# A change to a kernel

A Trainium2 kernel in Tile for eight cores. Each change is traced through the code before it is run; then its result is given, and at the end why.

## The inputs

From the reference program:

~~~python
D_MODEL = 2048
BATCH = 1
SEQ = 512
DEPTH = 2
SB_HEADS = 8
SB_HEAD_DIM = 128
SB_WIDTH = SB_HEADS * SB_HEAD_DIM
POOL_WINDOWS = (2, 4, 8, 16)
POOL_GROUPS = len(POOL_WINDOWS)
POOL_WIDTH = D_MODEL - SB_WIDTH
POOL_GROUP_DIM = POOL_WIDTH // POOL_GROUPS
MIX_WIDTH = SB_WIDTH + POOL_WIDTH
EVEN_IN = 4 * SB_WIDTH + 2 * POOL_WIDTH
BLOCK_Q = 128
RWKV_HEAD_DIM = 64
RWKV_HEADS = D_MODEL // RWKV_HEAD_DIM
DECAY_LORA = 96
ICLR_LORA = 96
GN_EPS = 64e-5
L2_EPS = 1e-12
LN_EPS = 1e-5
DEEPNORM_ALPHA = (2 * DEPTH) ** 0.25
DEEPNORM_BETA = (8 * DEPTH) ** -0.25
N_EVEN = (DEPTH + 1) // 2
N_ODD = DEPTH // 2
kernel_name = "hybrid_stickbreak_pool_rwkv7"
_drawn_inputs = setup_float32
def setup_float32(seed: int = 0) -> dict:
    key = jax.random.key(0)
    ks = list(jax.random.split(key, 32))
    f32 = jnp.float32
    def nrm(i, shape, scale):
        return scale * jax.random.normal(ks[i], shape, f32)
    def unif(i, shape, lo, hi):
        return jax.random.uniform(ks[i], shape, f32, lo, hi)
    D = D_MODEL
    H, N = RWKV_HEADS, RWKV_HEAD_DIM
    return {
        'x': nrm(0, (BATCH, SEQ, D), 1.0),
        'ev_w_in': nrm(1, (N_EVEN, D, EVEN_IN), D ** -0.5),
        'ev_w_pool': nrm(2, (N_EVEN, POOL_GROUPS, POOL_GROUP_DIM, POOL_GROUP_DIM), POOL_GROUP_DIM ** -0.5),
        'ev_pool_scale': 1.0 + nrm(3, (N_EVEN, POOL_WIDTH), 0.1),
        'ev_w_out': nrm(4, (N_EVEN, MIX_WIDTH, D), DEEPNORM_BETA * MIX_WIDTH ** -0.5),
        'od_mu': unif(5, (N_ODD, 6, D), 0.0, 1.0),
        'od_w_r': nrm(6, (N_ODD, D, D), D ** -0.5),
        'od_w_k': nrm(7, (N_ODD, D, D), D ** -0.5),
        'od_w_v': nrm(8, (N_ODD, D, D), D ** -0.5),
        'od_w_g': nrm(9, (N_ODD, D, D), D ** -0.5),
        'od_w0': unif(10, (N_ODD, D), -6.0, 1.0),
        'od_w1': nrm(11, (N_ODD, D, DECAY_LORA), D ** -0.5),
        'od_w2': nrm(12, (N_ODD, DECAY_LORA, D), 0.5 * DECAY_LORA ** -0.5),
        'od_a0': nrm(13, (N_ODD, D), 0.1),
        'od_a1': nrm(14, (N_ODD, D, ICLR_LORA), D ** -0.5),
        'od_a2': nrm(15, (N_ODD, ICLR_LORA, D), 0.5 * ICLR_LORA ** -0.5),
        'od_k_k': 0.85 + nrm(16, (N_ODD, D), 0.05),
        'od_k_a': 1.0 + nrm(17, (N_ODD, D), 0.05),
        'od_r_k': nrm(18, (N_ODD, H, N), 0.1),
        'od_gn_w': 1.0 + nrm(19, (N_ODD, D), 0.05),
        'od_gn_b': nrm(20, (N_ODD, D), 0.02),
        'od_w_o': nrm(21, (N_ODD, D, D), DEEPNORM_BETA * D ** -0.5),
        'ln_g': 1.0 + nrm(22, (DEPTH, D), 0.02),
        'ln_b': nrm(23, (DEPTH, D), 0.02),
    }
def setup_float32(seed=0):
    import zlib
    import numpy as np
    out = dict(_drawn_inputs(seed))
    spreads = {}
    factors = {'ev_pool_scale': 4.506,
     'od_w1': 8.0,
     'od_w2': 8.0,
     'od_a0': 8.0,
     'od_k_k': 38.881,
     'od_k_a': 6.398,
     'od_gn_w': 7.106,
     'od_gn_b': 26.939}
    for name, (base, spread) in spreads.items():
        noise = np.random.default_rng([zlib.crc32(name.encode()), seed]).standard_normal(out[name].shape)
        drawn = base * np.exp(spread * noise) if base else spread * noise
        out[name] = __import__('jax').numpy.asarray(drawn.astype(out[name].dtype))
    for name, factor in factors.items():
        out[name] = (out[name] * factor).astype(out[name].dtype)
    return out
def setup_inputs():
    return {k: jnp.asarray(v).astype(jnp.bfloat16) for k, v in setup_float32(0).items()}
~~~

## The kernel

This version passes the check below. Parts that the changes do not touch are left out, as marked.

~~~python
import math
from collections import deque
from contextlib import ExitStack
from concourse import mybir
import concourse.bass as bass
from concourse.libnrt import PhysicalAddress, get_dma_mask_from_physical, logical_to_physical_core_id
BF = mybir.dt.bfloat16
F32 = mybir.dt.float32
I32 = mybir.dt.int32
I16 = mybir.dt.int16
ACT = mybir.ActivationFunctionType
ALU = mybir.AluOpType
RG = [list(range(8))]
ALPHA = 4.0 ** 0.25
LN_EPS = 1e-5
GN_EPS = 64e-5
C0 = math.exp(-0.5) / 2.0
ds = bass.ds
CORES = ("core_a", "core_b", "hbm")
def input_shard_spec():
    spec = {
        "ev_w_pool": (None, ("core_a", "core_b"), None, "hbm"),
        "ev_pool_scale": (None, CORES),
        "ev_w_out": (None, None, CORES),
        "od_mu": (None, None, CORES),
        "od_w1": (None, CORES, None),
        "od_a1": (None, CORES, None),
        "od_w2": (None, None, CORES),
        "od_a2": (None, None, CORES),
        "od_r_k": (None, CORES, None),
    }
    for n in ("od_w_r", "od_w_k", "od_w_v", "od_w_g"):
        spec[n] = (None, None, CORES)
    for n in ("od_w0", "od_a0", "od_k_k", "od_k_a", "od_gn_w", "od_gn_b"):
        spec[n] = (None, CORES)
    return spec
def bc(ap, n):
    p, f = ap.shape
    return ap.unsqueeze(1).to_broadcast([p, n, f])
def kernel(tc, ins, outs):
    nc = tc.nc
    pid = nc.partition_id()
    V, S, G, T = nc.vector, nc.scalar, nc.gpsimd, nc.tensor
    with ExitStack() as es:
        cst = es.enter_context(tc.sbuf_pool(name="cst", bufs=1))
        ps = es.enter_context(tc.psum_pool(name="ps", bufs=1))
        def pt(dtype=F32, tag="ps", bufs=4):
            return ps.tile([128, 512] if dtype == F32 else [128, 1024], dtype, tag=tag, bufs=bufs, name="pst")
        def pj():
            return pt(F32, "pj", 4)
        def ag(o, i, stream):
            with tc.collective(replica_groups=RG, shared_outs=[o], sems=1, stream=stream) as cc:
                (r,) = cc.sems
                n = cc.remote_dma_broadcast_einops(o, i, remote_sem=r, repeat="R p f -> S p R f")
                cc.wait_inc(r, n, acquire=[o])
        def a2a(o, i, stream):
            with tc.collective(replica_groups=RG, shared_outs=[o], sems=1, stream=stream) as cc:
                (r,) = cc.sems
                n = cc.remote_dma_broadcast_einops(o, i, remote_sem=r, rearrange="R p S f -> S p R f")
                cc.wait_inc(r, n, acquire=[o])
        l0 = tc.sbuf_pool(name="l0", bufs=1)
        p0 = l0.__enter__()
        cnt = p0.tile([128, 16], F32, name="cnt")
        G.iota(cnt[:], pattern=[[1, 16]], base=1, channel_multiplier=0, allow_small_or_imprecise_dtypes=True)
        x = ins["x"][0]
        xr = cst.tile([128, 4, 2048], BF, tag="b0", name="xr")
        xview = x.rearrange("(a p) d -> p a d", p=128)
        win = ins["ev_w_in"][0].rearrange("(k p) n -> p k n", p=128)
        w4 = cst.tile([128, 4, 16, 128], BF, tag="b1", name="w4")
        wq, wk, wv, wga = [w4[:, i] for i in range(4)]
        wu = p0.tile([128, 16, 128], BF, name="wu")
        wgb = p0.tile([128, 16, 128], BF, name="wgb")
        grp = pid // 2
        def ldx(j):
            nc.sync.dma_start(out=xr[:, :, 512 * j:512 * j + 512], in_=xview[:, :, 512 * j:512 * j + 512])
        ldx(0)
        ldx(1)
        nc.sync.dma_start(out=wu[:], in_=win[:, :, ds(pid * 128 + 4096, 128)])
        ldx(2)
        ldx(3)
        nc.sync.dma_start(out=wq, in_=win[:, :, ds(pid * 128, 128)])
        nc.sync.dma_start(out=wk, in_=win[:, :, ds(pid * 128 + 1024, 128)])
        wpool = p0.tile([128, 2, 128], BF, name="wpool")
        nc.sync.dma_start(out=wpool[:], in_=ins["ev_w_pool"][0][0].rearrange("(i p) d -> p i d", p=128))
        nc.sync.dma_start(out=wv, in_=win[:, :, ds(pid * 128 + 2048, 128)])
        prow = cst.tile([32, 128], BF, name="prow")
        V.memset(prow[:], 0.0)
        rows = {}
        nrow = [0]
        def prm(name, src, n):
            rows[name] = nrow[0]
            nc.sync.dma_start(out=prow[nrow[0]:nrow[0] + n, :], in_=src)
            nrow[0] += n
        prm("mu", ins["od_mu"][0].rearrange("m (a f) -> (m a) f", a=2), 12)
        for nm in ["od_w0", "od_a0", "od_k_k", "od_k_a", "od_gn_w", "od_gn_b"]:
            prm(nm, ins[nm][:, :].rearrange("o (a f) -> (o a) f", a=2), 2)
        prm("od_r_k", ins["od_r_k"][0].flatten().rearrange("(a f) -> a f", a=2), 2)
        prm("g0", ins["ln_g"][0:1, ds(pid * 256, 256)].rearrange("o (a f) -> (o a) f", a=2), 2)
        prm("b0", ins["ln_b"][0:1, ds(pid * 256, 256)].rearrange("o (a f) -> (o a) f", a=2), 2)
        prm("ps", ins["ev_pool_scale"][0:1, :], 1)
        ident = cst.tile([128, 128], BF, name="ident")
        onesb = cst.tile([128, 128], BF, name="onesb")
        nones = cst.tile([128, 128], BF, name="nones")
        ntri = cst.tile([128, 128], BF, name="ntri")
        V.memset(onesb[:], 1.0)
        V.memset(nones[:], -1.0)
        G.affine_select(out=ident[:], in_=onesb[:], pattern=[[-1, 128]], compare_op=ALU.is_equal, fill=0.0, base=0, channel_multiplier=1)
        G.affine_select(out=ntri[:], in_=nones[:], pattern=[[-1, 128]], compare_op=ALU.is_ge, fill=0.0, base=0, channel_multiplier=1)
        xo = cst.tile([128, 4, 256], BF, name="xo")
        wl = {}
        def ldw(eng, nm, tag=None):
            wl[nm] = cst.tile([128, 16, 256], BF, tag=tag or "t_" + nm, name="t_" + nm)
            eng.dma_start(out=wl[nm][:], in_=ins[nm][0].rearrange("(k p) n -> p k n", p=128))
        tab = p0.tile([128, 8, 4], F32, name="tab")
        V.memset(tab[:], 0.0)
# ... lines 116 to 119 left out
        gsel = p0.tile([128, 4], F32, name="gsel")
        V.tensor_copy(gsel[:], tab[:, ds(pid, 1), :].rearrange("p a b -> p (a b)"))
        V.tensor_scalar(cnt[:], cnt[:], gsel[:, 3:4], None, ALU.min)
        V.reciprocal(cnt[:], cnt[:])
        rw = cnt[:, 15:16]
        xT = cst.tile([128, 16, 512], BF, tag="b2", name="xT")
        def trx(kt):
            pq = pt(BF)
            for a in range(4):
                T.transpose(pq[:, 128 * a:128 * a + 128], xr[:, a, 128 * kt:128 * kt + 128], ident[:])
            if kt % 2 == 0:
                V.tensor_copy(xT[:, kt, :], pq[:, 0:512])
            else:
                S.copy(xT[:, kt, :], pq[:, 0:512])
        def qk(o, w, r):
            for kt in r:
                T.matmul(o[:], w[:, kt, :], xT[:, kt, :], start=(kt == 0), stop=(kt == 15))
        uo = pj()
        for kt in range(8):
            trx(kt)
# ... lines 140 to 143 left out
        for kt in range(12, 16):
            trx(kt)
        qk(uo, wu, range(12, 16))
        ub = p0.tile([128, 512], BF, name="ub")
        um = p0.tile([128, 8, 512], BF, name="um")
        V.tensor_copy(ub[:], uo[:])
        scr = p0.tile([1, 8], BF, name="scr")
        with tc.manual_schedule(engines={mybir.EngineType.Pool, mybir.EngineType.SP}):
            ag(um[:], ub[:], "u")
            nc.sync.dma_start(out=scr[:], in_=um[0:1, 0, 0:8])
            nc.sync.dma_start(out=wgb[:], in_=win[:, :, ds(pid * 128 + 5120, 128)])
            nc.sync.dma_start(out=wga, in_=win[:, :, ds(pid * 128 + 3072, 128)])
            wout = cst.tile([128, 16, 256], BF, tag="wo", name="wout")
            nc.sync.dma_start(out=wout[:], in_=ins["ev_w_out"][0].rearrange("(k p) n -> p k n", p=128))
            w1 = cst.tile([128, 2, 2, 96], BF, name="w1")
            nc.sync.dma_start(out=w1[:, 0, :, :], in_=ins["od_w1"][0].rearrange("(a p) n -> p a n", p=128))
            nc.sync.dma_start(out=w1[:, 1, :, :], in_=ins["od_a1"][0].rearrange("(a p) n -> p a n", p=128))
            w2 = cst.tile([96, 2, 256], BF, name="w2")
            nc.sync.dma_start(out=w2[:, 0, :], in_=ins["od_w2"][0])
            nc.sync.dma_start(out=w2[:, 1, :], in_=ins["od_a2"][0])
            nc.sync.dma_start(out=xo[:], in_=xview[:, :, ds(pid * 256, 256)])
            ldw(nc.sync, "od_w_k")
            ldw(nc.sync, "od_w_v")
        def proj(w, c0=0):
            o = pj()
            for kt in range(16):
                T.matmul(o[:], w[:, kt, c0:c0 + 128], xT[:, kt, :], start=(kt == 0), stop=(kt == 15))
            return o
        oq = proj(wq)
        qT = p0.tile([128, 512], BF, name="qT")
        S.activation(qT[:], oq[:], ACT.Copy, scale=128.0 ** -0.5)
        ok = proj(wk)
        kT = p0.tile([128, 512], BF, name="kT")
        S.copy(kT[:], ok[:])
        mx = pj()
        for i in range(2):
            T.matmul(mx[:], wpool[:, i, :], um[:, ds(grp * 2 + i, 1), :], start=(i == 0), stop=(i == 1))
        vv = p0.tile([128, 4, 128], BF, name="vv")
        vt0 = p0.tile([128, 512], BF, name="vt0")
        o = proj(wv)
        S.copy(vt0[:], o[:])
        zp = []
        sp = p0.tile([128, 4, 512], BF, name="sp")
        for j in range(4):
            n = 512 - 128 * j
            z = pt()
            zp.append(z)
            T.matmul(z[:, 0:n], kT[:, 128 * j:128 * j + 128], qT[:, 128 * j:512], start=True, stop=False, skip_group_check=True)
            S.activation(sp[:, j, 128 * j:512], z[:, 0:n], ACT.Softplus)
            d = sp[:, j, 128 * j:128 * j + 128]
            G.affine_select(out=d, in_=d, pattern=[[1, 128]], compare_op=ALU.is_gt, fill=0.0, base=0, channel_multiplier=-1)
        mo = p0.tile([128, 2, 512], BF, name="mo")
        mixA = p0.tile([128, 2, 8, 256], BF, name="mixA")
        mixB = p0.tile([128, 8, 512], BF, name="mixB")
        sg = p0.tile([128, 2, 512], F32, name="sg")
        u = p0.tile([128, 512], F32, name="u")
        acc = p0.tile([128, 512], F32, name="accA")
        acc2 = p0.tile([128, 512], F32, name="accB")
        pooled = p0.tile([128, 512], F32, name="pooled")
        V.tensor_copy(u[:], mx[:])
        V.tensor_copy(acc[:, 0:1], u[:, 0:1])
        V.tensor_tensor(acc[:, 1:512], u[:, 1:512], u[:, 0:511], ALU.add)
        cur, nxt = acc, acc2
        for k in range(1, 4):
            sh = 2 ** k
            V.tensor_copy(nxt[:, 0:sh], cur[:, 0:sh])
            V.scalar_tensor_tensor(nxt[:, sh:512], cur[:, 0:512 - sh], gsel[:, k - 1:k], cur[:, sh:512], ALU.mult, ALU.add)
            cur, nxt = nxt, cur
        V.tensor_tensor(nxt[:, 0:16], cur[:, 0:16], cnt[:], ALU.mult)
        V.tensor_tensor(pooled[:, 0:16], nxt[:, 0:16], u[:, 0:16], ALU.subtract)
        V.scalar_tensor_tensor(pooled[:, 16:512], cur[:, 16:512], rw, u[:, 16:512], ALU.mult, ALU.subtract)
        pp = pt(BF)
        T.transpose(pp[:, 0:32], prow[:], ident[0:32, 0:32])
        par = cst.tile([128, 32], F32, name="par")
        V.tensor_copy(par[:], pp[:, 0:32])
        def pc(name, j=0):
            r = rows[name] + j
            return par[:, r:r + 1]
        def mu(m, j):
            return pc("mu", 2 * m + j)
        der = cst.tile([128, 32], F32, name="der")
        nder = [0]
        def derive(name, n, *args):
            k = nder[0]
            nder[0] += n
            r = rows[name]
            V.tensor_scalar(der[:, k:k + n], par[:, r:r + n], *args)
            return [der[:, k + i:k + i + 1] for i in range(n)]
        (psh,) = derive("ps", 1, 0.5, None, ALU.mult)
        gbp = proj(wgb)
        th2 = p0.tile([128, 512], F32, name="th2")
        S.activation(th2[:], gbp[:], ACT.Tanh, scale=0.5)
        V.scalar_tensor_tensor(sg[:, 1, :], th2[:], 1.0, gbp[:], ALU.add, ALU.mult)
        V.scalar_tensor_tensor(mo[:, 1, :], pooled[:], psh, sg[:, 1, :], ALU.mult, ALU.mult)
        with tc.manual_schedule(engines={mybir.EngineType.Pool}):
            ag(mixB[:], mo[:, 1, :], "b")
        pq = pt(BF)
        for a in range(4):
            T.transpose(pq[:, 128 * a:128 * a + 128], vt0[:, 128 * a:128 * a + 128], ident[:])
        S.copy(vv[:].rearrange("p a d -> p (a d)"), pq[:, 0:512])
        wt = p0.tile([128, 4, 512], BF, name="wt")
        for j in range(4):
            n = 512 - 128 * j
            z = zp[j]
            T.matmul(z[:, 0:n], ntri[:], sp[:, j, 128 * j:512], start=False, stop=(j == 3), skip_group_check=True)
            for j2 in range(j + 1, 4):
                T.matmul(z[:, 128 * (j2 - j):n], nones[:], sp[:, j2, 128 * j2:512], start=False, stop=(j2 == 3), skip_group_check=True)
            S.activation(wt[:, j, 128 * j:512], z[:, 0:n], ACT.Exp)
            d = wt[:, j, 128 * j:128 * j + 128]
            G.affine_select(out=d, in_=d, pattern=[[1, 128]], compare_op=ALU.is_gt, fill=0.0, base=0, channel_multiplier=-1)
        ga = [None, None]
        th = p0.tile([128, 512], F32, name="th")
        def gate(h):
            hs = slice(256 * h, 256 * h + 256)
            ga[h] = pj()
            for kt in range(16):
                T.matmul(ga[h][:, 0:256], wga[:, kt, :], xT[:, kt, hs], start=(kt == 0), stop=(kt == 15))
            S.activation(th[:, hs], ga[h][:, 0:256], ACT.Tanh, scale=0.5)
            V.scalar_tensor_tensor(sg[:, 0, hs], th[:, hs], 1.0, ga[h][:, 0:256], ALU.add, ALU.mult)
        def gated(h):
            hs = slice(256 * h, 256 * h + 256)
            V.scalar_tensor_tensor(mo[:, 0, hs], oa[:, hs], 0.5, sg[:, 0, hs], ALU.mult, ALU.mult)
        gate(0)
        oa = pj()
        for j in range(4):
            T.matmul(oa[:, 128 * j:512], vv[:, j, :], wt[:, j, 128 * j:512], start=(j == 0), stop=(j == 3), skip_group_check=True)
        gated(0)
        gate(1)
        gated(1)
        with tc.manual_schedule(engines={mybir.EngineType.Pool}):
            with tc.collective(replica_groups=RG, shared_outs=[mixA[:]], sems=2, stream="a") as cc:
                n = [cc.remote_dma_broadcast_einops(mixA[:, h], mo[:, 0, 256 * h:256 * h + 256], remote_sem=cc.sems[h], repeat="R p f -> S p R f") for h in range(2)]
                for h in range(2):
                    cc.wait_inc(cc.sems[h], n[h], acquire=[mixA[:, h]])
            ldw(G, "od_w_r")
        w0h = derive("od_w0", 2, 0.5, None, ALU.mult)
        a0h = derive("od_a0", 2, 0.5, None, ALU.mult)
        kah = derive("od_k_a", 2, 0.5, None, ALU.mult)
        kac = derive("od_k_a", 2, -0.5, 1.0, ALU.mult, ALU.add)
        nkk = derive("od_k_k", 2, -0.5, None, ALU.mult)
        g0a = derive("g0", 2, ALPHA, None, ALU.mult)
        b0a = derive("b0", 2, ALPHA, None, ALU.mult)
        k = nder[0]
        nder[0] += 6
        r = rows["mu"] + 4
        V.tensor_scalar(der[:, k:k + 2], par[:, r:r + 2], -1.0, 1.0, ALU.mult, ALU.add)
        for i, nm in enumerate(("g0", "b0")):
            V.tensor_tensor(der[:, k + 2 + 2 * i:k + 4 + 2 * i], der[:, k:k + 2], par[:, rows[nm]:rows[nm] + 2], ALU.mult)
        g0k = [der[:, k + 2 + j:k + 3 + j] for j in range(2)]
        b0k = [der[:, k + 4 + j:k + 5 + j] for j in range(2)]
        gwh = derive("od_gn_w", 2, 0.5, None, ALU.mult)
        gbh = derive("od_gn_b", 2, 0.5, None, ALU.mult)
        gneps = cst.tile([128, 1], F32, name="gneps")
        G.memset(gneps[:], GN_EPS)
        w1m = cst.tile([128, 2, 2, 96], BF, name="w1m")
        w1s = cst.tile([128, 2, 2, 96], BF, name="w1s")
        for i, m in enumerate([1, 4]):
            for j in range(2):
                V.tensor_scalar(w1m[:, i, j, :], w1[:, i, j, :], mu(m, j), None, ALU.mult)
                V.tensor_tensor(w1s[:, i, j, :], w1[:, i, j, :], w1m[:, i, j, :], ALU.subtract)
        bones = cst.tile([128, 128], BF, name="bones")
        boneh = cst.tile([128, 128], BF, name="boneh")
        bonem = cst.tile([128, 128], BF, name="bonem")
        cmat = cst.tile([128, 128], BF, name="cmat")
        for t, v in ((bones, 1.0), (boneh, 0.5), (bonem, 1.0 / 64)):
            G.memset(t[:], 0.0)
            G.memset(t[0:64, 0:64], v)
            G.memset(t[64:128, 64:128], v)
        V.tensor_tensor(cmat[:], ident[:], bonem[:], ALU.subtract)
        bonehr = cst.tile([128, 2, 128], BF, name="bonehr")
        for j in range(2):
            V.tensor_scalar(bonehr[:, j, :], boneh[:], pc("od_r_k", j), None, ALU.mult)
        pairm = cst.tile([128, 128], F32, name="pairm")
        for h in range(2):
            for h2 in range(2):
                V.tensor_scalar(pairm[64 * h:64 * h + 64, 64 * h2:64 * h2 + 64], ident[64 * h:64 * h + 64, 64 * h:64 * h + 64], 0.5, None, ALU.mult)
        ones32 = cst.tile([128, 128], F32, name="ones32")
        G.memset(ones32[:], 1.0)
        ip = cst.tile([128, 32], I32, name="ip")
        jf = cst.tile([128, 32], I32, name="jf")
        G.iota(ip[:], pattern=[[0, 32]], base=0, channel_multiplier=1)
        G.iota(jf[:], pattern=[[1, 32]], base=0, channel_multiplier=0)
        V.tensor_scalar(ip[:], ip[:], 31, None, ALU.bitwise_and)
        gtl = cst.tile([128, 2, 32], F32, name="gtl")
        V.tensor_tensor(gtl[:, 0, :], ip[:], jf[:], ALU.is_gt)
        V.tensor_tensor(gtl[:, 1, :], jf[:], ip[:], ALU.is_gt)
        V.tensor_tensor(ip[:], ip[:], jf[:], ALU.bitwise_xor)
        yy = cst.tile([128, 2, 32], F32, name="yy")
        for i in range(2):
            V.tensor_tensor(yy[:, i, :], ip[:], gtl[:, i, :], ALU.mult)
        Ip = cst.tile([128, 32], BF, name="Ip")
        V.tensor_scalar(Ip[:], ip[:], 0, None, ALU.is_equal)
        mstr = cst.tile([128, 32], I16, name="mstr")
        V.tensor_scalar(mstr[:], yy[:, 1, :], 1.0, None, ALU.is_ge)
        ge = cst.tile([128, 6, 32], F32, name="ge")
        lvlL = cst.tile([128, 5, 32], I16, name="lvlL")
# ... lines 340 to 342 left out
        lvU0 = cst.tile([128, 32], I16, name="lvU0")
        V.tensor_scalar(ge[:, 0, :], yy[:, 1, :], 2.0, None, ALU.is_ge)
        V.tensor_tensor(lvU0[:], mstr[:], ge[:, 0, :], ALU.subtract)
        NTb = [cst.tile([128, 8, 128], BF, name="NTb%d" % j) for j in range(2)]
        mstrb = cst.tile([128, 32], BF, name="mstrb")
        V.tensor_copy(mstrb[:], mstr[:])
        NTp = [cst.tile([128, 8, 32], BF, name="NTp%d" % j) for j in range(2)]
        Tp = [cst.tile([128, 8, 32], BF, name="Tp%d" % j) for j in range(2)]
        TTp = [cst.tile([128, 8, 32], BF, name="TTp%d" % j) for j in range(2)]
        T11 = [cst.tile([64, 8, 64], BF, name="T11%d" % j) for j in range(2)]
        TT = [cst.tile([128, 8, 128], BF, name="TT%d" % j) for j in range(2)]
# ... lines 354 to 358 left out
        def warm(n, rhs):
            o = pj()
            for i in range(n):
                T.matmul(o[:, 0:rhs.shape[1]], ident[:], rhs, start=True, stop=True)
        yp = [pt() for _ in range(4)]
        for r in range(8):
            for a in range(4):
                T.matmul(yp[a][:, 0:256], mixB[:, r, 128 * a:128 * a + 128], wout[:, 8 + r, :], start=(r == 0), stop=False)
        for a in range(4):
            for r in range(8):
                T.matmul(yp[a][:, 0:256], mixA[:, a // 2, r, 128 * (a % 2):128 * (a % 2) + 128], wout[:, r, :], start=False, stop=(r == 7))
        s0 = p0.tile([128, 4, 256], F32, name="s0")
        st = p0.tile([128, 8], F32, name="st")
        junk0 = p0.tile([128, 256], BF, name="junk0")
        for a in range(4):
            V.scalar_tensor_tensor(s0[:, a, :], xo[:, a, :], ALPHA, yp[a][:, 0:256], ALU.mult, ALU.add, accum_out=st[:, a:a + 1])
            S.activation(junk0[:], s0[:, a, :], ACT.Square, accum_out=st[:, 4 + a:5 + a])
        sta = p0.tile([128, 8, 8], F32, name="sta")
        ag(sta[:], st[:], "c")
        tot0 = p0.tile([128, 8], F32, name="tot0")
        V.tensor_reduce(tot0[:], sta[:].rearrange("p r f -> p f r"), mybir.AxisListType.X, ALU.add)
        V.tensor_scalar(tot0[:], tot0[:], 1.0 / 2048, None, ALU.mult)
        m2 = p0.tile([128, 4], F32, name="m2")
        V.tensor_tensor(m2[:], tot0[:, 0:4], tot0[:, 0:4], ALU.mult)
        V.scalar_tensor_tensor(m2[:], tot0[:, 4:8], LN_EPS, m2[:], ALU.add, ALU.subtract)
        rs0 = p0.tile([128, 4], F32, name="rs0")
        S.activation(rs0[:], m2[:], ACT.Abs_reciprocal_sqrt)
        nmr = p0.tile([128, 2], F32, name="nmr")
        V.scalar_tensor_tensor(nmr[:], tot0[:, 2:4], -1.0, rs0[:, 2:4], ALU.mult, ALU.mult)
        warm(10, junk0[:])
        xn = p0.tile([128, 4, 256], BF, name="xn")
        pq2 = [pt(BF) for _ in range(2)]
        for a in (0, 2, 1, 3):
            if a < 2:
# ... lines 393 to 395 left out
            for j in range(2):
                T.transpose(pq2[j][:, 128 * a:128 * a + 128], xn[:, a, 128 * j:128 * j + 128], ident[:])
        xc = cst.tile([128, 2, 512], BF, name="xc")
        xx = cst.tile([128, 2, 512], BF, name="xx")
        mkk = cst.tile([128, 2, 512], BF, name="mkk")
        pk = p0.tile([128, 2, 512], BF, name="pk")
        for j in range(2):
            S.activation(mkk[:, j, :], pq2[j][:, 0:512], ACT.Identity, scale=g0k[j], bias=b0k[j])
            V.tensor_scalar(xc[:, j, :], pq2[j][:, 0:512], pc("g0", j), pc("b0", j), ALU.mult, ALU.add)
            V.tensor_scalar(pk[:, j, :], xc[:, j, :], mu(2, j), None, ALU.mult)
            V.tensor_tensor(mkk[:, j, 1:512], mkk[:, j, 1:512], pk[:, j, 0:511], ALU.add)
        for j in range(2):
            V.tensor_tensor(xx[:, j, 1:512], xc[:, j, 0:511], xc[:, j, 1:512], ALU.subtract)
            V.tensor_scalar(xx[:, j, 0:1], xc[:, j, 0:1], -1.0, None, ALU.mult)
        l0.__exit__(None, None, None)
        p1 = es.enter_context(tc.sbuf_pool(name="l1", bufs=1))
        lp = p1.tile([128, 8, 2, 64], F32, tag="lp", name="lp")
        G.memset(lp[96:128, :, :, :], 0.0)
        for i in range(2):
            h = pt()
            for j in range(2):
                T.matmul(h[0:96, :], w1s[:, i, j, :], xc[:, j, :], start=(j == 0), stop=False, skip_group_check=True)
                T.matmul(h[0:96, 1:512], w1m[:, i, j, :], xc[:, j, 0:511], start=False, stop=(j == 1), skip_group_check=True)
            S.copy(lp[0:96, :, i, :], h[0:96, :].rearrange("p (s t) -> p s t", s=8))
        xca = cst.tile([128, 8, 2, 64], BF, name="xca")
        xcr = cst.tile([128, 8, 2, 64], BF, name="xcr")
        for j in range(2):
            S.activation(xca[:, :, j, :], pq2[j][:, 0:512].rearrange("p (s t) -> p s t", s=8), ACT.Identity, scale=g0a[j], bias=b0a[j])
        lr = cst.tile([128, 8, 128], F32, tag="lr", name="lr")
        gath = {}
        mks = {}
        def mix(nm, m):
            mk = p1.tile([128, 2, 512], BF, tag="mk", bufs=4, name="mk_" + nm)
            for j in range(2):
                V.tensor_scalar(mk[:, j, :], xx[:, j, :], mu(m, j), None, ALU.mult)
                V.tensor_tensor(mk[:, j, :], mk[:, j, :], xc[:, j, :], ALU.add)
            mks[nm] = mk
        def ag2(o, i, stream):
            with tc.collective(replica_groups=RG, shared_outs=[o], sems=2, stream=stream) as cc:
                n = [cc.remote_dma_broadcast_einops(o[:, j], i[:, j, :], remote_sem=cc.sems[j], repeat="R p f -> S p R f") for j in range(2)]
                for j in range(2):
                    cc.wait_inc(cc.sems[j], n[j], acquire=[o[:, j]])
        def mix_ag(nm, stream, tag):
            gath[nm] = cst.tile([128, 2, 8, 512], BF, tag=tag, name="g_" + nm)
            ag2(gath[nm][:], mks[nm][:], stream)
        ls = p1.tile([128, 128], F32, name="ls")
        lh = p1.tile([128, 128], BF, name="lh")
        lha = cst.tile([128, 8, 128], BF, name="lha")
        pool_order = tc.manual_schedule(engines={mybir.EngineType.Pool, mybir.EngineType.SP})
        pool_order.__enter__()
        mks["k"] = mkk
        gath["k"] = cst.tile([128, 2, 8, 512], BF, tag="b0", name="g_k")
        ag(gath["k"][:, 0], mks["k"][:, 0, :], "e0")
        a2a(lr[:], lp[:].rearrange("p s i t -> p s (i t)"), "d")
        ag(gath["k"][:, 1], mks["k"][:, 1, :], "e1")
        V.tensor_reduce(ls[:], lr[:].rearrange("p r f -> p f r"), mybir.AxisListType.X, ALU.add)
        S.activation(lh[:, 0:64], ls[:, 0:64], ACT.Tanh)
        V.tensor_copy(lh[:, 64:128], ls[:, 64:128])
        ag(lha[:], lh[:], "d")
        mix("v", 3)
        mix_ag("v", "f", "b1")
        ldw(G, "od_w_g")
        mix("r", 0)
        mix_ag("r", "g", "b2")
        a2a(xcr[:].rearrange("p r j t -> p r (j t)"), xca[:].rearrange("p s j t -> p s (j t)"), "d")
        mix("g", 5)
        def lora(i, j):
            h = pt()
            T.matmul(h[:], w2[:, i, 128 * j:128 * j + 128], lha[0:96, :, 64 * i:64 * i + 64], start=True, stop=True)
            return h
        def f2(nm, dt=F32, tag=None):
            return p1.tile([128, 2, 512], dt, tag=tag or nm, name=nm)
        def c4(ap):
            return ap.rearrange("p (c t) -> p c t", c=4)
        cs = p1.tile([128, 2, 4, 129], F32, name="cs")
        ep = p1.tile([128, 2, 4, 129], F32, name="ep")
# ... lines 472 to 476 left out
        dg = p1.tile([128, 2, 3, 128], BF, name="dg")
        def projT(nm, j, o, r):
            w = wl["od_w_" + nm]
            g = gath[nm]
            for i in r:
                T.matmul(o[:], w[:, 2 * (i % 8) + i // 8, 128 * j:128 * j + 128], g[:, i // 8, i % 8, :], start=(i == 0), stop=(i == 15))
        kp = [pj(), pj()]
        kq2 = [p1.tile([128, 512], BF, tag="kq2%d" % j, name="kq2%d" % j) for j in range(2)]
        rn = [p1.tile([128, 512], F32, name="rn%d" % j) for j in range(2)]
        un = [p1.tile([128, 512], F32, name="un%d" % j) for j in range(2)]
        def sumsq(j):
            ss = pt()
            T.matmul(ss[:], bones[:], kq2[j][:], start=True, stop=True)
            S.activation(rn[j][:], ss[:], ACT.Abs_reciprocal_sqrt)
        def kprep(j):
            V.scalar_tensor_tensor(un[j][:], rn[j][:], 1e12, kp[j][:], ALU.min, ALU.mult)
            V.scalar_tensor_tensor(BT[:, j, :], un[j][:], nkk[j], tham[:, j, :], ALU.mult, ALU.mult)
            return V.scalar_tensor_tensor(c4(KQ[:, j, :]), c4(un[j][:]), pc("od_k_k", j), ep[:, j, :, 0:128], ALU.mult, ALU.mult)
        hw, ha, tw = [None, None], [None, None], [None, None]
        pe_order = tc.manual_schedule(engines={mybir.EngineType.PE})
        pe_order.__enter__()
        warm(24, xc[:, 1, :])
        projT("k", 0, kp[0], range(8))
        projT("k", 1, kp[1], range(8))
        projT("k", 0, kp[0], range(8, 16))
        S.activation(kq2[0][:], kp[0][:], ACT.Square, scale=pc("od_k_k", 0))
        for j in range(2):
            hw[j] = lora(0, j)
            ha[j] = lora(1, j)
        for j in range(2):
            tw[j] = p1.tile([128, 512], F32, tag="rn%d" % j, name="tw")
            S.activation(tw[j][:], hw[j][:], ACT.Tanh, scale=0.5, bias=w0h[j])
            S.activation(tha[:, j, :], ha[j][:], ACT.Tanh, scale=0.5, bias=a0h[j])
        for j in range(2):
            for c in range(4):
                V.tensor_tensor_scan(cs[:, j, c, 1:129], ones32[:], tw[j][:, 128 * c:128 * c + 128], 0.0, ALU.add, ALU.add)
            S.activation(c4(em[:, j, :]), cs[:, j, :, 1:129], ACT.Exp, scale=C0)
            S.activation(ep[:, j, :, :], cs[:, j, :, :], ACT.Exp, scale=-C0)
        for j in range(2):
            V.scalar_tensor_tensor(tham[:, j, :], tha[:, j, :], 1.0, em[:, j, :], ALU.add, ALU.mult)
            if j == 1:
                projT("k", j, kp[j], range(8, 16))
                S.activation(kq2[j][:], kp[j][:], ACT.Square, scale=pc("od_k_k", j))
        def kmix(j):
            km = p1.tile([128, 512], F32, tag="km", bufs=1, name="km")
            V.tensor_scalar(km[:], tha[:, j, :], kah[j], kac[j], ALU.mult, ALU.add)
            V.tensor_tensor(kme[:, j, :], km[:], em[:, j, :], ALU.mult)
        def k2(j):
            V.tensor_tensor(K2[:, j, :], kp[j][:], kme[:, j, :], ALU.mult)
        mix_ag("g", "h", "b0")
        wof = [None] * 16
        wov = ins["od_w_o"][0].rearrange("(k p) n -> p k n", p=128)
        def ldwo(tag, k0, n):
            t = cst.tile([128, n, 2048], BF, tag=tag, name="wof%d" % k0)
            nc.sync.dma_start(out=t[:], in_=wov[:, k0:k0 + n, :])
            for i in range(n):
                wof[k0 + i] = t[:, i, :]
        Vt = p1.tile([128, 4, 256], BF, name="Vt")
        Z = cst.tile([128, 4, 4, 128], BF, tag="lr", name="Z")
        WY = p1.tile([128, 4, 4, 128], BF, tag="lp", name="WY")
        BPt = p1.tile([128, 3, 256], BF, name="BPt")
        KPt = p1.tile([128, 3, 256], BF, name="KPt")
        vT = f2("vT", BF)
        AkT = p1.tile([128, 4, 4, 128], BF, tag="em", name="AkT")
        RbT = p1.tile([128, 4, 4, 128], BF, tag="tha", name="RbT")
        RkT = p1.tile([128, 4, 4, 129], BF, tag="cs", name="RkT")
        def vproj(j):
            o = pj()
            for i in range(4):
                projT("v", j, o, range(4 * i, 4 * i + 4))
                if i == 3:
                    S.copy(vT[:, j, :], o[:])
                yield 1.0
        def vtrans(j):
            pq = pt(BF)
            for c in range(4):
                T.transpose(pq[:, 128 * c:128 * c + 128], vT[:, j, 128 * c:128 * c + 128], ident[:])
            V.tensor_copy(Vt[:, :, 128 * j:128 * j + 128], pq[:, 0:512].rearrange("p (c d) -> p c d", c=4))
            yield 0.3
        def kqtrans(j):
            pq = pt(BF)
            for c in range(4):
                T.transpose(pq[:, 128 * c:128 * c + 128], KQ[:, j, 128 * c:128 * c + 128], ident[:])
            S.copy(Z[:, 2 * j:2 * j + 2, :, 0:64], pq[:, 0:512].rearrange("p (c q d) -> p q c d", c=4, q=2))
            yield 0.3
        def decayed(j):
            for src, dst in ((BT, BPt), (K2, KPt)):
                o = pt()
                for c in range(3):
                    T.matmul(o[:, 128 * c:128 * c + 128], src[:, j, 128 * c:128 * c + 128], dg[:, j, c, :], start=True, stop=True)
                (S.copy if dst is BPt else V.tensor_copy)(dst[:, :, 128 * j:128 * j + 128], o[:, 0:384].rearrange("p (c d) -> p c d", c=3))
                yield 0.4
        def score(dst, L, Rr, j, op):
            for q in range(2):
                o = pt()
                for c in range(4):
                    sl = slice(128 * c, 128 * c + 128)
                    T.matmul(o[:, sl], L[64 * q:64 * q + 64, j, sl], Rr[64 * q:64 * q + 64, j, sl], start=True, stop=True)
                d = dst[:, 2 * j + q, :, 0:128]
                if q == 0:
                    S.copy(d, c4(o[:]))
                else:
                    V.tensor_copy(d, c4(o[:]))
                G.affine_select(out=d, in_=d, pattern=[[0, 4], [1, 128]], compare_op=op, fill=0.0, base=0, channel_multiplier=-1)
                yield 0.45
        def akv(j):
            o = pt()
            for q in range(2):
                for c in range(4):
                    T.matmul(o[:, 256 * q + 64 * c:256 * q + 64 * c + 64], AkT[:, 2 * j + q, c, :], Vt[:, c, 64 * (2 * j + q):64 * (2 * j + q) + 64], start=True, stop=True)
            V.tensor_copy(Z[:, 2 * j:2 * j + 2, :, 64:128], o[:].rearrange("p (q c d) -> p q c d", q=2, c=4))
            yield 0.6
        def rproj(j):
            o = pj()
            for i in range(4):
                projT("r", j, o, range(4 * i, 4 * i + 4))
                if i == 3:
                    V.tensor_tensor(c4(RT[:, j, :]), c4(o[:]), ep[:, j, :, 1:129], ALU.mult)
                yield 1.0
        sgl = f2("sgl", F32, "tham")
        dum = p1.tile([128, 1], F32, name="dum")
        def gproj(j):
            o = pj()
            for i in range(4):
                projT("g", j, o, range(4 * i, 4 * i + 4))
                if i == 3:
                    tg = p1.tile([128, 512], F32, tag="rn%d" % j, name="tg")
                    S.activation(tg[:], o[:], ACT.Tanh, scale=0.5)
                    if j == 1:
                        S.activation(dum[:], tg[:, 0:1], ACT.Abs_reciprocal_sqrt)
                    V.scalar_tensor_tensor(sgl[:, j, :], tg[:], 1.0, o[:], ALU.add, ALU.mult)
                yield 1.0
        gB = f2("gB", F32, "kme")
        def bonus(j):
            rk = p1.tile([128, 512], BF, name="rk")
            G.tensor_tensor(rk[:], RT[:, j, :], K2[:, j, :], ALU.mult)
            o = pt()
            T.matmul(o[:], bonehr[:, j, :], rk[:], start=True, stop=True)
            V.tensor_tensor(gB[:, j, :], o[:], vT[:, j, :], ALU.mult)
            yield 0.3
        def inverse(j):
            NT, Nb, Tj, TTj, Tf, t11 = NTp[j], NTb[j], Tp[j], TTp[j], TT[j], T11[j]
            NTf = p1.tile([128, 8, 128], BF, name="NTf%d" % j)
            X1 = p1.tile([128, 8, 32], BF, name="X1%d" % j)
            X6 = p1.tile([128, 8, 64], BF, name="X6%d" % j)
            sl4 = [slice(32 * b, 32 * b + 32) for b in range(4)]
            def p32(t):
                return t[:, 0:256].rearrange("p (u d) -> p u d", u=8)
            def diag():
                for s in sl4[0:3]:
                    V.tensor_copy(Tf[s, :, s], TTj[s, :, :])
                for s in sl4[3:4]:
                    S.copy(Tf[s, :, s], TTj[s, :, :])
# ... lines 630 to 699 left out
        Mt = p1.tile([128, 2, 2, 64], BF, name="Mt")
        Sst = p1.tile([128, 2, 4, 64], BF, name="Sst")
        QT = p1.tile([128, 2, 4, 128], BF, name="QT")
        oT = [p1.tile([128, 512], BF, tag="kq2%d" % j, name="oT%d" % j) for j in range(2)]
        mo1 = p1.tile([128, 2, 512], BF, tag="mk", bufs=4, name="mo1")
        oO, oN = [None, None], [None, None]
        def hsl(h):
            return slice(64 * h, 64 * h + 64)
        def tz(j):
            for q in range(2):
                o = pt()
                for c in range(4):
                    T.matmul(o[:, 128 * c:128 * c + 128], TT[j][:, 4 * q + c, :], Z[:, 2 * j + q, c, :], start=True, stop=True)
                if q == 0:
                    S.copy(WY[:, :, 2 * j + q, :], c4(o[:]))
                else:
                    V.tensor_copy(WY[:, :, 2 * j + q, :], c4(o[:]))
                yield 0.5
# ... lines 718 to 736 left out
        def qtm(j):
            o = pt()
            for c in range(1, 4):
                for q in range(2):
                    h = 2 * j + q
                    T.matmul(o[64 * q:64 * q + 64, 128 * c:128 * c + 128], WY[:, c, h, 0:64], RbT[:, h, c, :], start=True, stop=True)
            V.tensor_tensor(QT[:, j, 1:4, :], o[:, 128:512].rearrange("p (c t) -> p c t", c=3), RT[:, j, 128:512].rearrange("p (c t) -> p c t", c=3), ALU.add)
            yield 0.6
        def chain(j, c):
            o = oN[j]
            for q in range(2):
                s = slice(64 * q, 64 * q + 64)
                T.matmul(o[s, 64 * c:64 * c + 64], Mt[s, j, c - 1, :], Sst[s, j, c, :], start=False, stop=True, skip_group_check=True)
            V.tensor_copy(Sst[:, j, c + 1, :], o[:, 64 * c:64 * c + 64])
            yield 0.2
# ... lines 752 to 766 left out
        def ostate(j):
            o = oO[j]
            for c in range(1, 4):
                for q in range(2):
                    s = slice(64 * q, 64 * q + 64)
                    T.matmul(o[s, 128 * c:128 * c + 128], Sst[s, j, c, :], QT[s, j, c, :], start=False, stop=True, skip_group_check=True)
            yield 0.6
        og = [cst.tile([128, 8, 64], BF, name="og%d" % j) for j in range(2)]
        def gn(j):
# ... lines 776 to 781 left out
            o2 = p1.tile([128, 512], BF, tag="kq2%d" % j, name="o2")
            S.activation(o2[:], oc[:], ACT.Square)
            av = p1.tile([128, 512], F32, tag="un%d" % j, name="av")
# ... lines 785 to 788 left out
            rr = p1.tile([128, 512], F32, tag="rn%d" % j, name="rr")
# ... lines 790 to 794 left out
        def steps(g, n=1000):
            for _ in range(n):
                try:
                    next(g)
                except StopIteration:
                    return
        def pump(t):
            while t > 0.1 and fill:
                try:
                    t -= next(fill[0]) or 0.3
                except StopIteration:
                    fill.popleft()
        def part(g, n):
            for _ in range(n):
                yield next(g)
        fill = deque()
        i0, i1 = inverse(0), inverse(1)
        v0, v1, g0, g1 = vproj(0), vproj(1), gproj(0), gproj(1)
# ... lines 813 to 821 left out
        with tc.manual_schedule(engines={mybir.EngineType.Activation}):
# ... lines 823 to 845 left out
        def resid():
            for b in range(2):
                y[b] = pt()
            for k in range(16):
                h, b = divmod(k // 4, 2)
                T.matmul(y[b][64 * h:64 * h + 64, 128 * (k % 4):128 * (k % 4) + 128], xcr[:, k // 2, k % 2, :], ident[:], start=(k % 4 == 0), stop=False, skip_group_check=True)
            yield 1.0
        def omm(r, j, b):
            for h in range(2):
                T.matmul(y[b][64 * h:64 * h + 64, :], og[j][:, r, :], wof[2 * r + j][:, 1024 * h + 512 * b:1024 * h + 512 * b + 512],
                         start=False, stop=(j == 1 and r == 7), skip_group_check=True)
        def first_half(r0, r1):
            for r in range(r0, r1):
                for b in range(2):
                    omm(r, 0, b)
            yield 2.0
        late = {}
        def load_rest():
            ldwo("b2", 10, 4)
            ldwo("t_od_w_r", 14, 2)
            yield 0.1
        def load_last():
            gb2 = late['gb2'] = cst.tile([128, 2, 1024], BF, tag="t_od_w_g", name="gb2")
            for i, nm in enumerate(["ln_g", "ln_b"]):
                for h in range(2):
                    nc.sync.dma_start(out=gb2[64 * h:64 * h + 64, i, :], in_=ins[nm][1:2, 1024 * h:1024 * h + 1024].to_broadcast([64, 1024]))
            fa = late['fa'] = cst.tile([128, 8, 4, 256], BF, tag="b0", name="fa")
            nc.sync.dma_start(out=fa[:].rearrange("p (k s) q c -> p k (s q c)", k=4), in_=wov[:, 0:4, :])
            yield 0.1
        def weave(*gs):
            gs = deque(gs)
            while gs:
                try:
                    yield next(gs[0])
                    gs.rotate(-1)
                except StopIteration:
                    gs.popleft()
        def seq(*gs):
            for g in gs:
                yield from g
# ... lines 886 to 909 left out
        bst = p1.tile([128, 2, 6], F32, name="bst")
        for b in range(2):
            V.bn_stats(bst[:, b, :], y[b][:])
        mv = p1.tile([128, 2], F32, name="mv")
# ... lines 914 to 917 left out
        tot1 = p1.tile([128, 2], F32, name="tot1")
        m21 = p1.tile([128, 1], F32, name="m21")
        rs1 = p1.tile([128, 1], F32, name="rs1")
        fo = p1.tile([128, 4, 256], BF, tag="KQ", name="fo")
        with tc.manual_schedule(engines={mybir.EngineType.DVE}):
# ... lines 923 to 926 left out
            for q in range(4):
                cols = slice(256 * q, 256 * q + 256)
                t1 = p1.tile([128, 256], F32, tag="un%d" % (q % 2), name="t1")
# ... lines 930 to 957 left out
~~~

## The check

Each version is built for the chip and then run in the instruction-level simulator with its race detector on. The run must end, and the outputs must be finite and agree with the reference within bounds. A version can fail by a data race, a semaphore race, a deadlock, NaN or inf, wrong values, a read of memory that it has not written, or a refusal by the build. The simulator fills memory that was never written with NaN and refuses most reads of bytes that still belong to an earlier tile. Tile gives a tile its slot at its first write; tiles of one tag take their slots in the order in which the code first writes them, while other ready work may be reordered; a deadlock over slots is found when the kernel is built.

## Change 1, to the kernel above

~~~diff
--- before.py
+++ after.py
@@ -91,13 +91,6 @@
             rows[name] = nrow[0]
             nc.sync.dma_start(out=prow[nrow[0]:nrow[0] + n, :], in_=src)
             nrow[0] += n
-        prm("mu", ins["od_mu"][0].rearrange("m (a f) -> (m a) f", a=2), 12)
-        for nm in ["od_w0", "od_a0", "od_k_k", "od_k_a", "od_gn_w", "od_gn_b"]:
-            prm(nm, ins[nm][:, :].rearrange("o (a f) -> (o a) f", a=2), 2)
-        prm("od_r_k", ins["od_r_k"][0].flatten().rearrange("(a f) -> a f", a=2), 2)
-        prm("g0", ins["ln_g"][0:1, ds(pid * 256, 256)].rearrange("o (a f) -> (o a) f", a=2), 2)
-        prm("b0", ins["ln_b"][0:1, ds(pid * 256, 256)].rearrange("o (a f) -> (o a) f", a=2), 2)
-        prm("ps", ins["ev_pool_scale"][0:1, :], 1)
         ident = cst.tile([128, 128], BF, name="ident")
         onesb = cst.tile([128, 128], BF, name="onesb")
         nones = cst.tile([128, 128], BF, name="nones")
@@ -150,38 +143,32 @@
         scr = p0.tile([1, 8], BF, name="scr")
         with tc.manual_schedule(engines={mybir.EngineType.Pool, mybir.EngineType.SP}):
             ag(um[:], ub[:], "u")
-            nc.sync.dma_start(out=scr[:], in_=um[0:1, 0, 0:8])
+            nc.sync.dma_start(out=scr[:], in_=ub[0:1, 0:8])
             nc.sync.dma_start(out=wgb[:], in_=win[:, :, ds(pid * 128 + 5120, 128)])
             nc.sync.dma_start(out=wga, in_=win[:, :, ds(pid * 128 + 3072, 128)])
+            prm("mu", ins["od_mu"][0].rearrange("m (a f) -> (m a) f", a=2), 12)
+            for nm in ["od_w0", "od_a0", "od_k_k", "od_k_a", "od_gn_w", "od_gn_b"]:
+                prm(nm, ins[nm][:, :].rearrange("o (a f) -> (o a) f", a=2), 2)
+            prm("od_r_k", ins["od_r_k"][0].flatten().rearrange("(a f) -> a f", a=2), 2)
+            prm("g0", ins["ln_g"][0:1, ds(pid * 256, 256)].rearrange("o (a f) -> (o a) f", a=2), 2)
+            prm("b0", ins["ln_b"][0:1, ds(pid * 256, 256)].rearrange("o (a f) -> (o a) f", a=2), 2)
+            prm("ps", ins["ev_pool_scale"][0:1, :], 1)
             wout = cst.tile([128, 16, 256], BF, tag="wo", name="wout")
             nc.sync.dma_start(out=wout[:], in_=ins["ev_w_out"][0].rearrange("(k p) n -> p k n", p=128))
-            w1 = cst.tile([128, 2, 2, 96], BF, name="w1")
-            nc.sync.dma_start(out=w1[:, 0, :, :], in_=ins["od_w1"][0].rearrange("(a p) n -> p a n", p=128))
-            nc.sync.dma_start(out=w1[:, 1, :, :], in_=ins["od_a1"][0].rearrange("(a p) n -> p a n", p=128))
-            w2 = cst.tile([96, 2, 256], BF, name="w2")
-            nc.sync.dma_start(out=w2[:, 0, :], in_=ins["od_w2"][0])
-            nc.sync.dma_start(out=w2[:, 1, :], in_=ins["od_a2"][0])
             nc.sync.dma_start(out=xo[:], in_=xview[:, :, ds(pid * 256, 256)])
-            ldw(nc.sync, "od_w_k")
-            ldw(nc.sync, "od_w_v")
         def proj(w, c0=0):
             o = pj()
             for kt in range(16):
                 T.matmul(o[:], w[:, kt, c0:c0 + 128], xT[:, kt, :], start=(kt == 0), stop=(kt == 15))
             return o
+        pe0 = tc.manual_schedule(engines={mybir.EngineType.PE})
+        pe0.__enter__()
         oq = proj(wq)
         qT = p0.tile([128, 512], BF, name="qT")
         S.activation(qT[:], oq[:], ACT.Copy, scale=128.0 ** -0.5)
         ok = proj(wk)
         kT = p0.tile([128, 512], BF, name="kT")
         S.copy(kT[:], ok[:])
-        mx = pj()
-        for i in range(2):
-            T.matmul(mx[:], wpool[:, i, :], um[:, ds(grp * 2 + i, 1), :], start=(i == 0), stop=(i == 1))
-        vv = p0.tile([128, 4, 128], BF, name="vv")
-        vt0 = p0.tile([128, 512], BF, name="vt0")
-        o = proj(wv)
-        S.copy(vt0[:], o[:])
         zp = []
         sp = p0.tile([128, 4, 512], BF, name="sp")
         for j in range(4):
@@ -192,10 +179,17 @@
             S.activation(sp[:, j, 128 * j:512], z[:, 0:n], ACT.Softplus)
             d = sp[:, j, 128 * j:128 * j + 128]
             G.affine_select(out=d, in_=d, pattern=[[1, 128]], compare_op=ALU.is_gt, fill=0.0, base=0, channel_multiplier=-1)
+        vv = p0.tile([128, 4, 128], BF, name="vv")
+        vt0 = p0.tile([128, 512], BF, name="vt0")
+        o = proj(wv)
+        S.copy(vt0[:], o[:])
         mo = p0.tile([128, 2, 512], BF, name="mo")
         mixA = p0.tile([128, 2, 8, 256], BF, name="mixA")
         mixB = p0.tile([128, 8, 512], BF, name="mixB")
         sg = p0.tile([128, 2, 512], F32, name="sg")
+        mx = pj()
+        for i in range(2):
+            T.matmul(mx[:], wpool[:, i, :], um[:, ds(grp * 2 + i, 1), :], start=(i == 0), stop=(i == 1))
         u = p0.tile([128, 512], F32, name="u")
         acc = p0.tile([128, 512], F32, name="accA")
         acc2 = p0.tile([128, 512], F32, name="accB")
@@ -212,7 +206,21 @@
         V.tensor_tensor(nxt[:, 0:16], cur[:, 0:16], cnt[:], ALU.mult)
         V.tensor_tensor(pooled[:, 0:16], nxt[:, 0:16], u[:, 0:16], ALU.subtract)
         V.scalar_tensor_tensor(pooled[:, 16:512], cur[:, 16:512], rw, u[:, 16:512], ALU.mult, ALU.subtract)
-        pp = pt(BF)
+        pq = pt(BF, "pj", 4)
+        for a in range(4):
+            T.transpose(pq[:, 128 * a:128 * a + 128], vt0[:, 128 * a:128 * a + 128], ident[:])
+        S.copy(vv[:].rearrange("p a d -> p (a d)"), pq[:, 0:512])
+        wt = p0.tile([128, 4, 512], BF, name="wt")
+        for j in range(4):
+            n = 512 - 128 * j
+            z = zp[j]
+            T.matmul(z[:, 0:n], ntri[:], sp[:, j, 128 * j:512], start=False, stop=(j == 3), skip_group_check=True)
+            for j2 in range(j + 1, 4):
+                T.matmul(z[:, 128 * (j2 - j):n], nones[:], sp[:, j2, 128 * j2:512], start=False, stop=(j2 == 3), skip_group_check=True)
+            S.activation(wt[:, j, 128 * j:512], z[:, 0:n], ACT.Exp)
+            d = wt[:, j, 128 * j:128 * j + 128]
+            G.affine_select(out=d, in_=d, pattern=[[1, 128]], compare_op=ALU.is_gt, fill=0.0, base=0, channel_multiplier=-1)
+        pp = pt(BF, "pj", 4)
         T.transpose(pp[:, 0:32], prow[:], ident[0:32, 0:32])
         par = cst.tile([128, 32], F32, name="par")
         V.tensor_copy(par[:], pp[:, 0:32])
@@ -235,22 +243,17 @@
         S.activation(th2[:], gbp[:], ACT.Tanh, scale=0.5)
         V.scalar_tensor_tensor(sg[:, 1, :], th2[:], 1.0, gbp[:], ALU.add, ALU.mult)
         V.scalar_tensor_tensor(mo[:, 1, :], pooled[:], psh, sg[:, 1, :], ALU.mult, ALU.mult)
-        with tc.manual_schedule(engines={mybir.EngineType.Pool}):
+        with tc.manual_schedule(engines={mybir.EngineType.Pool, mybir.EngineType.SP}):
             ag(mixB[:], mo[:, 1, :], "b")
-        pq = pt(BF)
-        for a in range(4):
-            T.transpose(pq[:, 128 * a:128 * a + 128], vt0[:, 128 * a:128 * a + 128], ident[:])
-        S.copy(vv[:].rearrange("p a d -> p (a d)"), pq[:, 0:512])
-        wt = p0.tile([128, 4, 512], BF, name="wt")
-        for j in range(4):
-            n = 512 - 128 * j
-            z = zp[j]
-            T.matmul(z[:, 0:n], ntri[:], sp[:, j, 128 * j:512], start=False, stop=(j == 3), skip_group_check=True)
-            for j2 in range(j + 1, 4):
-                T.matmul(z[:, 128 * (j2 - j):n], nones[:], sp[:, j2, 128 * j2:512], start=False, stop=(j2 == 3), skip_group_check=True)
-            S.activation(wt[:, j, 128 * j:512], z[:, 0:n], ACT.Exp)
-            d = wt[:, j, 128 * j:128 * j + 128]
-            G.affine_select(out=d, in_=d, pattern=[[1, 128]], compare_op=ALU.is_gt, fill=0.0, base=0, channel_multiplier=-1)
+            nc.sync.dma_start(out=scr[:], in_=mo[0:1, 1, 0:8])
+            w1 = cst.tile([128, 2, 2, 96], BF, name="w1")
+            nc.sync.dma_start(out=w1[:, 0, :, :], in_=ins["od_w1"][0].rearrange("(a p) n -> p a n", p=128))
+            nc.sync.dma_start(out=w1[:, 1, :, :], in_=ins["od_a1"][0].rearrange("(a p) n -> p a n", p=128))
+            w2 = cst.tile([96, 2, 256], BF, name="w2")
+            nc.sync.dma_start(out=w2[:, 0, :], in_=ins["od_w2"][0])
+            nc.sync.dma_start(out=w2[:, 1, :], in_=ins["od_a2"][0])
+            ldw(nc.sync, "od_w_k")
+            ldw(nc.sync, "od_w_v")
         ga = [None, None]
         th = p0.tile([128, 512], F32, name="th")
         def gate(h):
@@ -367,6 +370,7 @@
         for a in range(4):
             for r in range(8):
                 T.matmul(yp[a][:, 0:256], mixA[:, a // 2, r, 128 * (a % 2):128 * (a % 2) + 128], wout[:, r, :], start=False, stop=(r == 7))
+        pe0.__exit__(None, None, None)
         s0 = p0.tile([128, 4, 256], F32, name="s0")
         st = p0.tile([128, 8], F32, name="st")
         junk0 = p0.tile([128, 256], BF, name="junk0")
~~~

### Trace

1. Hunks in the diff's order.
   - 1: the nine `prm` calls (31 rows of `prow`) leave their place before `ident`.
   - 2: in the first Pool/SP block `scr` is filled from `ub` instead of `um`. The `prm` calls come after `wga`; `w1`, `w2`, `od_w_k` and `od_w_v` leave. `pe0`, a manual order on PE, opens before `oq`. `mx`, `vv`, `vt0` and `o` leave.
   - 3: `proj(wv)` comes after the z loop, and `mx` after it (tag `pj`).
   - 4: `pq` and the whole `wt` loop come before `pp`; both tiles change from tag `ps` to `pj`.
   - 5: the second collective block also orders SP. It takes a second `scr` fill from `mo` and the moved loads.
   - 6: `pe0` closes after the `yp` matmuls.

2. `prow`: who writes it, and before which read? `V.memset(prow[:], 0.0)` stays early. Rows by count: mu 12, six names at 2 give 24, od_r_k 26, g0 28, b0 30, ps 31. The tile has 32, and row 31 keeps the memset zero. `rows` is first looked up, in the printed lines, in `derive("ps", ...)`, after the moved calls. The first byte read is `T.transpose(pp[:, 0:32], prow[:], ...)`, also after the moved calls. Each DMA overwrites memset bytes and the transpose reads DMA bytes; both are ordinary tile dependencies, for which Tile emits the waits. Lines 116 to 119 are left out but stand in the `tab` setup; nothing printed suggests that they use `par`. Closed.

3. `scr` from `ub[0:1, 0:8]`: the shape is [1, 8] on both sides, both bf16. The bytes come from `V.tensor_copy(ub[:], uo[:])`, in the code before the block. The broadcast also only reads `ub`, so nothing conflicts. What left with the old line is SP's wait for `um`. Did anything lean on it? The loads behind it write `wgb`, a quarter of `w4`, `wout` and `xo`, none of which a remote core writes in these lines. The reader of `um` is `mx`, which comes after `cc.wait_inc(r, n, acquire=[o])` with o = `um[:]`, so its order comes from the acquire and not from `scr`.

4. The second `scr` fill reads `mo[0:1, 1, 0:8]`, again [1, 8], after `V.scalar_tensor_tensor(mo[:, 1, :], ...)`. It overwrites the first fill, a write after a write by two DMAs. The Trainium skill's DMA page says that two DMAs on one queue are not ordered by the queue and need the completion semaphore. Here both name the tile `scr`, so Tile sees the pair and supplies that wait. The later `gated` writes go to `mo[:, 0, hs]`, other bytes.

5. Can SP hang at that fill? It needs `mo[:, 1]`, hence `pooled`, `psh` and `sg[:, 1]`. Those need `um`, `prow` and `wgb`. `wgb` and `prow` are loaded by SP in the first block, ahead of the fill; `um` comes through Pool. Nothing behind the fill (`w1`, `w2`, `od_w_k`, `od_w_v`) feeds `mo[:, 1]`. `wga`, needed by `gate`, is also ahead of it, as are `wout` and `xo`. There is no loop.

6. First readers of the moved loads: `w1` in `V.tensor_scalar(w1m...)`, `w2` in `lora`, `wl["od_w_k"]` in `projT`. All stand after the second block, under the same names. The destination tags `t_od_w_k` and `t_od_w_v` get their first tiles there.

7. PSUM space: is a BF tile under `pj` legal? `pt(BF, "pj", 4)` gives [128, 1024] x 2 bytes = 2,048 bytes per partition, and the F32 one 512 x 4 = 2,048. Four `ps` and four `pj` fill 8 banks, as the tag counts did before.

8. `pj` in first-write order, four slots:
   - uo s0, oq s1, ok s2, o(wv) s3;
   - mx s0 after the `ub` copy, pq s1 after `qT`, pp s2 after `kT`, gbp s3 after `vt0`;
   - ga[0] s0 after `u` is copied, oa s1 after `vv`, ga[1] s2 after `par`.

   `oa` is still wanted by `gated(1)`, which needs `ga[1]`. Slot s2 is free by then, so `oa` need not let go first. The next `pj` tiles are the two `kp`, long after.

9. `ps`: sixteen `trx` tiles, then zp[0..3] holding all four slots. The old `pp` and `pq` would have asked for a fifth while zp was live; under the new PE order that would matter, but they now use `pj`. The next `ps` tiles are `yp[0..3]`, each free once `S.activation(wt..., ACT.Exp)` has read its z. All four Exps precede `yp` in code and none waits for `yp`.

10. The forced PE order against the other engines. `mx` waits for the remote `um`; every core sends `ub` before any PE instruction of `pe0` is needed for it. `pq` waits for `S.copy(vt0)`. The first `ntri` matmul waits for Pool's `affine_select` on `sp`, whose source needs only the z matmuls, earlier in PE order. `gbp` then leads to `ag(mixB[:], ...)`. Could Pool sit in b's wait with an `sp` select queued behind it? The send reads `mo[:, 1]`, which needs `gbp`, which PE order places behind the matmuls that need all `sp` selects. So a schedule that respects dependencies puts the selects first.

11. The `wt` selects may fall on either side of b's wait. If behind, `oa` waits until all cores send b; b on each core needs `gbp` only, not `oa`. Stream "a" comes later still and depends on both gates. In `yp`, the eight `mixB` rounds precede the `mixA` ones, the order in which the collectives finish. No core waits in a ring.

12. Accumulation in z: does a moved matmul disturb the open group? The first z matmul has `start=True`, and the adders have `start=False`. The skill's PSUM page says that a first matmul clears the written bits of its whole bank and quadrants. In between come `o`, `mx` and `pq`, in `pj` banks; zp keeps its own banks. For j = 0 the adders cover 512, then 384, 256 and 128 columns at offsets 128, 256, 384; for j = 3 only `ntri` runs over 128. All fall in columns set by the start. The Softplus read before the adders is a tracked dependency on the same tile.

13. Nesting: `pe0` names only PE; the three Pool or Pool/SP blocks inside it close before it exits, and the engines are disjoint. `pe_order` inside `pool_order` has the same form. Lines 354 to 358, inside `pe0`, are left out; the verdict does not rest on them. No tile is added, so SBUF does not grow.

14. Weighed: no fault found in the printed lines. The riskiest place is `pp` and `pq` under the fixed PE order while zp holds every `ps` slot, and `pt(BF, "pj", 4)` closes it. The removed wait on `um` is closed by the acquire in `ag`. The forecast is that the version passes, with some doubt left for the builder's handling of the long PE order.

Verdict before the run: it passes the check (chance of passing: 87 in 100).

### Result

The version passed the check.

## Why change 1 passed

A near version deadlocked:

~~~text
concourse.bass_interp.DeadlockException: Deadlock detected!
Tile pst_393 (needed by I-394, InstMatmult from kernel.py::211) is waiting for a slot of tag 'ps' of pool 'ps' (bufs=4); all of that tag's slots are held by pst_334, pst_338, pst_342, pst_346.
If the tiles on a line above must be live at the same time, raise bufs= for their tag or give some of them another tag.
Core 0, ins I-395, InstMatmult from kernel.py::211 deadlocked waiting for instruction I-394, InstMatmult from kernel.py::211 to start in instruction I-395
Core 0, ins I-396, InstMatmult from kernel.py::211 deadlocked waiting for instruction I-394, InstMatmult from kernel.py::211 to start in instruction I-396
[cut]
~~~

From that version to this one:

~~~diff
--- before.py
+++ after.py
@@ -207,5 +207,5 @@
         V.tensor_tensor(pooled[:, 0:16], nxt[:, 0:16], u[:, 0:16], ALU.subtract)
         V.scalar_tensor_tensor(pooled[:, 16:512], cur[:, 16:512], rw, u[:, 16:512], ALU.mult, ALU.subtract)
-        pq = pt(BF)
+        pq = pt(BF, "pj", 4)
         for a in range(4):
             T.transpose(pq[:, 128 * a:128 * a + 128], vt0[:, 128 * a:128 * a + 128], ident[:])
@@ -221,5 +221,5 @@
             d = wt[:, j, 128 * j:128 * j + 128]
             G.affine_select(out=d, in_=d, pattern=[[1, 128]], compare_op=ALU.is_gt, fill=0.0, base=0, channel_multiplier=-1)
-        pp = pt(BF)
+        pp = pt(BF, "pj", 4)
         T.transpose(pp[:, 0:32], prow[:], ident[0:32, 0:32])
         par = cst.tile([128, 32], F32, name="par")
~~~

The change encloses the attention front in `pe0`, so TensorE runs in code order, and it keeps the four `vt0` transposes into `pq` ahead of the `wt` loop. At that point the four `zp` tiles hold all four slots of tag `ps`. Each still awaits its later `T.matmul(z..., ntri...)`, the first three also `nones` matmuls, and its `S.activation(wt..., ACT.Exp)`, and those matmuls stand behind the `pq` transposes. A `ps` tile for `pq` could then never get a slot. `pq = pt(BF, "pj", 4)` prevents this: `pj` rotates past tiles already read, such as `oq`, copied to `qT`.

The near version shows the fault. By the numbering of its diff, kernel.py::211 is the transpose under `pq = pt(BF)`. The message says pst_393 waits for tag 'ps', held by pst_334, 338, 342 and 346, likely the four `zp` tiles. The rule on slots comes from the message; the PE order comes from the code.

In the earlier passing kernel `pp` and `pq` also used `ps` with `zp` live, but no manual order bound TensorE there. The `ntri` and `nones` matmuls, which first-write no `ps` tile, could run ahead and free a slot.

On a chip. No chip run of this version is shown, and a pass in the simulator leaves that open.

The trace in hindsight. The forecast was right. Step 9 decided it; steps 7 and 8 support it.
False:
- Step 1, "nine `prm` calls": six statements, eleven executed calls.
- Step 3, loads "write `wgb`, a quarter of `w4`, `wout` and `xo`": also `prow`.
- Step 8, "The next `pj` tiles are the two `kp`": `warm(10, junk0[:])` and `warm(24, xc[:, 1, :])` each first-write one before them.
- Step 9, "old `pp` and `pq`... would matter": at its new place `pp` follows the `wt` matmuls, so only `pq` is stuck.
- Steps 10 and 11, Pool "in b's wait" and "If behind, `oa` waits": `cc.wait_inc` by default executes nothing and holds no engine.
- Step 11, b "needs `gbp` only": `mo[:, 1, :]` also reads `pooled` and `psh`, which come from `um` and `prow`; that it does not need `oa` is true.
- Step 13, "three Pool or Pool/SP blocks inside it": two; the first precedes `pe0`.

The pass settles the doubt about the long PE order in the build.

To carry over. When a manual order on TensorE is put around existing code, check each tile whose first write stands ahead of the last uses of the tiles holding every slot of its tag, since the matmuls that would free a slot can no longer run ahead.
